# A change to a kernel

A Trainium2 kernel in Tile. Each change is traced through the code before it is run; then its result is given, and at the end why.

## The inputs

From the reference program:

~~~python
D_MODEL = 1024
BATCH = 1
SEQ = 512
DEPTH = 2
N_EVEN = (DEPTH + 1) // 2
N_ODD = DEPTH // 2
HEAD_DIM = 64
D_CONV_A = D_MODEL // 2
N_FOX_HEADS = (D_MODEL // 2) // HEAD_DIM
D_FOX = N_FOX_HEADS * HEAD_DIM
SHORT_CONV_WIDTH = 3
CONFORMER_CONV_WIDTH = 31
BLOCK_Q = 128
_FF_RAW = -(-8 * D_MODEL // 3)
D_FF = -(-_FF_RAW // 256) * 256
RMS_EPS = 1e-6
LN_EPS = 1e-5
OFF_GB = 0
OFF_GC = OFF_GB + D_CONV_A
OFF_XA = OFF_GC + D_CONV_A
OFF_Q = OFF_XA + D_CONV_A
OFF_K = OFF_Q + D_FOX
OFF_V = OFF_K + D_FOX
OFF_F = OFF_V + D_FOX
D_IN_EVEN = OFF_F + N_FOX_HEADS
kernel_name = "hybrid_shortconv_fox_conformer_swiglu"
_drawn_inputs = setup_inputs
def setup_inputs(seed: int = 0) -> dict:
    key = jax.random.key(seed)
    ks = jax.random.split(key, 20)
    f32 = jnp.float32
    nrm = lambda k, shape, s: (jax.random.normal(k, shape, f32) * s)
    gain = lambda k, shape: 1.0 + 0.05 * jax.random.normal(k, shape, f32)
    return {
        "x": jax.random.normal(ks[0], (BATCH, SEQ, D_MODEL), f32),
        "norm_mix_pre": gain(ks[1], (DEPTH, D_MODEL)),
        "norm_mix_post": gain(ks[2], (DEPTH, D_MODEL)),
        "norm_ffn_pre": gain(ks[3], (DEPTH, D_MODEL)),
        "norm_ffn_post": gain(ks[4], (DEPTH, D_MODEL)),
        "w_in": nrm(ks[5], (N_EVEN, D_MODEL, D_IN_EVEN), D_MODEL ** -0.5),
        "b_forget": 1.0 + 3.0 * jax.random.uniform(ks[6], (N_EVEN, N_FOX_HEADS), f32),
        "w_short_conv": nrm(ks[7], (N_EVEN, SHORT_CONV_WIDTH, D_CONV_A), SHORT_CONV_WIDTH ** -0.5),
        "w_out": nrm(ks[8], (N_EVEN, D_CONV_A + D_FOX, D_MODEL), (D_CONV_A + D_FOX) ** -0.5),
        "w_pw1": nrm(ks[9], (N_ODD, D_MODEL, 2 * D_MODEL), D_MODEL ** -0.5),
        "b_pw1": nrm(ks[10], (N_ODD, 2 * D_MODEL), 0.02),
        "w_dw": nrm(ks[11], (N_ODD, CONFORMER_CONV_WIDTH, D_MODEL), CONFORMER_CONV_WIDTH ** -0.5),
        "b_dw": nrm(ks[12], (N_ODD, D_MODEL), 0.02),
        "ln_g": gain(ks[13], (N_ODD, D_MODEL)),
        "ln_b": nrm(ks[14], (N_ODD, D_MODEL), 0.02),
        "w_pw2": nrm(ks[15], (N_ODD, D_MODEL, D_MODEL), D_MODEL ** -0.5),
        "b_pw2": nrm(ks[16], (N_ODD, D_MODEL), 0.02),
        "w_ffn_in": nrm(ks[17], (DEPTH, D_MODEL, 2 * D_FF), D_MODEL ** -0.5),
        "w_ffn_out": nrm(ks[18], (DEPTH, D_FF, D_MODEL), D_FF ** -0.5),
    }
def setup_inputs(seed=0):
    import zlib
    import numpy as np
    out = dict(_drawn_inputs(seed))
    spreads = {}
    factors = {'b_pw1': 4.777, 'ln_b': 5.17, 'b_pw2': 3.138}
    for name, (base, spread) in spreads.items():
        noise = np.random.default_rng([zlib.crc32(name.encode()), seed]).standard_normal(out[name].shape)
        drawn = base * np.exp(spread * noise) if base else spread * noise
        out[name] = __import__('jax').numpy.asarray(drawn.astype(out[name].dtype))
    for name, factor in factors.items():
        out[name] = (out[name] * factor).astype(out[name].dtype)
    return out
~~~

## The kernel

This version passes the check below. Lines that stand in the diff are not repeated here, as marked.

~~~python
import numpy as np
import concourse.bass as bass
import concourse.tile as tile
from concourse import mybir
from concourse.masks import make_identity
F32 = mybir.dt.float32
FR = mybir.dt.float32r
I32 = mybir.dt.int32
AF = mybir.ActivationFunctionType
ALU = mybir.AluOpType
AX = mybir.AxisListType
P = 128
T = 512
D = 1024
NK = D // P
NF = 22
HALF = NF // 2
TB = T // P
HT = T // 2
# ... lines 20 to 27 stand in the diff
NEG = -3.0e38
BANKS = {"g": 4, "s": 2, "p": 1, "o": 1}
V_MIX_PRE = 0
V_MIX_POST = V_MIX_PRE + 16
V_FFN_PRE = V_MIX_POST + 16
V_FFN_POST = V_FFN_PRE + 16
V_SC = V_FFN_POST + 16
V_PW1 = V_SC + 12
V_DW = V_PW1 + 16
V_BDW = V_DW + 8 * TAPS
V_LNG = V_BDW + 8
V_LNB = V_LNG + 8
V_PW2 = V_LNB + 8
V_BF = V_PW2 + 8
NV = V_BF + 1
def trunk(tc, x, vec, w_in, w_v, w_f, w_out, w_fi, w_fo, w_p1, w_p2, out):
    nc = tc.nc
    act = nc.scalar.activation
    tt = nc.vector.tensor_tensor
    ts = nc.vector.tensor_scalar
    stt = nc.vector.scalar_tensor_tensor
    mm = nc.tensor.matmul
    with tc.tile_pool(name="sb", bufs=1) as sb, tc.tile_pool(
        name="ps", bufs=1, space=bass.MemoryType.PSUM
    ) as pp, tc.tile_pool(name="dr", bufs=1, space=bass.MemoryType.DRAM) as dr:
        uid = [0]
        def alloc(tag, shape=(P, T), dt=F32, bufs=1):
            uid[0] += 1
            return sb.tile(list(shape), dt, name=f"{tag}_{uid[0]}", tag=tag, bufs=bufs)
        def psum(tag="g", shape=(P, T)):
            uid[0] += 1
            return pp.tile(list(shape), F32, name=f"p{tag}_{uid[0]}", tag=f"p{tag}", bufs=BANKS[tag])
# ... lines 60 to 100 stand in the diff
            cursor[0] += 1
            ensure(i + 1 + ahead)
            assert split[i][0] == name, (split[i][0], name)
            return split[i][1], split[i][2]
        def blk(w, i):
            return w[0][:, i * P : (i + 1) * P], w[1][:, i * P : (i + 1) * P]
        def mm3(ps, wt, xt, first, last):
            wh, wl = wt
            xh, xl = xt
            mm(ps, wh, xh, start=first, stop=False)
            mm(ps, wh, xl, start=False, stop=False)
            mm(ps, wl, xh, start=False, stop=last)
        ident = alloc("ident", (P, P), F32)
        make_identity(nc, ident)
# ... lines 115 to 123 stand in the diff
            u = alloc("st_u", (P, 4), F32, 3)[:, :n]
            ts(out=a, in0=sums, scalar1=scale, scalar2=eps, op0=ALU.mult, op1=ALU.add)
            ts(out=y.bitcast(I32), in0=a.bitcast(I32), scalar1=-0.5, scalar2=float(0x5F3759DF),
# ... lines 127 to 186 stand in the diff
            for k in range(NK):
                mm3(ps, blk(w, k), (xh[k], xl[k]), k == 0, k == NK - 1)
            return ps
        xa = []
        for i in range(4):
            ps = gemm("in")
            t = alloc(f"h{i}")
            tt(out=t, in0=ps, in1=R, op=ALU.mult)
            xa.append(t)
        cv = []
        for i in range(4):
            ps = gemm("in")
            u = slot(20 + i % 2, (P, T + PAD), F32)
            t = alloc("t", bufs=3)
# ... lines 201 to 221 stand in the diff
            for j in range(2):
                k = 2 * c + j
                wh, wl = w[0][:, j * T : (j + 1) * T], w[1][:, j * T : (j + 1) * T]
                for b in range(TB):
                    bs = slice(b * P, (b + 1) * P)
                    mm(pv[b], xh[k][:, bs], wh, start=k == 0, stop=False)
                    mm(pv[b], xh[k][:, bs], wl, start=False, stop=False)
                    mm(pv[b], xl[k][:, bs], wh, start=False, stop=k == NK - 1)
        v = []
        for b in range(TB):
            vh, vl = slot(8 + 2 * b), slot(9 + 2 * b)
# ... lines 233 to 261 stand in the diff
                ps = gemm("in")
                t = alloc("t", bufs=3)
                stt(out=t, in0=ps, scalar=0.125 if j == 0 else 1.0, in1=R, op0=ALU.mult, op1=ALU.mult)
                if i % 2:
                    th, tl = slot(16 + 2 * j), slot(17 + 2 * j)
                else:
                    th, tl = alloc(f"m{4 + 2 * j}", dt=FR), alloc(f"m{5 + 2 * j}", dt=FR)
                act(th, t, AF.Copy)
# ... lines 270 to 275 stand in the diff
            nbs, nms = [], []
            for e in range(2):
                hd = 2 * i + e
                nb = alloc(f"h{e}")
                nc.scalar.dma_start(nb, cdram[hd : hd + 1, :].partition_broadcast(P))
                nm = alloc(f"h{2 + e}")
                nc.gpsimd.affine_select(
                    out=nm.rearrange("p (b j) -> p b j", b=TB), in_=nb.rearrange("p (b j) -> p b j", b=TB),
                    compare_op=ALU.is_ge, fill=NEG, base=0, pattern=[[0, TB], [-1, P]], channel_multiplier=1)
                nbs.append(nb)
                nms.append(nm)
            def blocks(t, e, b):
                if e == 0:
                    return t.rearrange("p (r j) -> p r j", j=512)[:, 0 : b + 1, b * P : (b + 1) * P]
                return t.rearrange("p (r j) -> p r j", j=640)[:, 3 - b : 4, (b + 1) * P : (b + 2) * P]
            for b in range(TB):
                for e in range(2):
                    hd = 2 * i + e
                    rows = slice(e * HD, (e + 1) * HD)
                    n = (b + 1) * P
                    bs = slice(b * P, n)
                    ps = psum("s")
                    qh, ql = q[0][rows, bs], q[1][rows, bs]
                    mm(ps[:, :n], qh, k[0][rows, :n], start=True, stop=False)
                    mm(ps[:, :n], qh, k[1][rows, :n], start=False, stop=False)
                    mm(ps[:, :n], ql, k[0][rows, :n], start=False, stop=True)
                    s = alloc(f"h{4 + (2 * b + e) % 4}")
                    cc = ccol[:, b * NH + hd : b * NH + hd + 1]
                    if b:
                        stt(out=s[:, : b * P], in0=nbs[e][:, : b * P], scalar=cc, in1=ps[:, : b * P],
                            op0=ALU.add, op1=ALU.add)
                    stt(out=s[:, bs], in0=nms[e][:, bs], scalar=cc, in1=ps[:, bs], op0=ALU.add, op1=ALU.add)
                    mx = alloc("mx", (P, 1), F32, 4)
                    sm = alloc("sm", (P, 1), F32, 4)
# ... lines 310 to 316 stand in the diff
                        nc.tensor.transpose(pt[:, o * P : (o + 1) * P], s[:, c * P : (c + 1) * P], ident)
                    pv3 = pt[:, :n].rearrange("p (r j) -> p r j", j=P)
                    act(blocks(pth, e, b), pv3, AF.Copy)
                    tt(out=blocks(ptl, e, b), in0=pv3, in1=blocks(pth, e, b), op=ALU.subtract)
            ys = 16 if i == 3 else 20 + 2 * i
            yh, yl = slot(ys), slot(ys + 1)
            vs = slice(i * P, (i + 1) * P)
            for e in range(2):
                rows = slice(e * HD, (e + 1) * HD)
                po = psum("o")
                for c in range(TB):
                    o = 640 * c if e == 0 else 640 * (3 - c) + P * (c + 1)
                    n = T - c * P
                    mm3(po[:, c * P :], (v[c][0][:, vs], v[c][1][:, vs]),
                        (pth[:, o : o + n], ptl[:, o : o + n]), c == 0, c == TB - 1)
                act(yh[rows], po[rows], AF.Copy)
                tt(out=yl[rows], in0=po[rows], in1=yh[rows], op=ALU.subtract)
            y.append((yh, yl))
        prev = qk(0)
        for i in range(4):
            if i < 3:
# ... lines 338 to 367 stand in the diff
                ps = psum("g")
# ... lines 369 to 425 stand in the diff
                for j in range(2):
                    w = take(name)
                    g = psum("g")
                    for k in range(NK):
# ... lines 430 to 448 stand in the diff
                cs = slice(c0, c0 + cn)
                if p % HALF not in g or g[p % HALF][0] != p:
                    g[p % HALF] = (p, slot(2 * (p % HALF)), slot(2 * (p % HALF) + 1))
                _, gh, gl = g[p % HALF]
                tg = alloc("t", bufs=3)[:, :cn]
                tu = alloc("t", bufs=3)[:, :cn]
                tt(out=tg, in0=pg, in1=R[:, cs], op=ALU.mult)
                act(tg, tg, AF.Silu)
                tt(out=tu, in0=pu, in1=R[:, cs], op=ALU.mult)
# ... lines 458 to 490 stand in the diff
            uh = slot(22 + i % 2, (P, T + PAD))
            ul = slot(24 + i % 2, (P, T + PAD))
# ... lines 493 to 534 stand in the diff
                uu[p] = slot(20 + p % 2, (P, T + PAD), F32)
                nc.gpsimd.memset(uu[p][:, :PAD], 0.0)
            ta = alloc("t", bufs=3)[:, :cn]
            tg = alloc("t", bufs=3)[:, :cn]
            tt(out=tg, in0=pg, in1=R[:, cs], op=ALU.mult)
            act(tg, tg, AF.Sigmoid, bias=col(V_PW1 + 8 + p))
            tt(out=ta, in0=pa, in1=R[:, cs], op=ALU.mult)
            stt(out=uu[p][:, PAD + c0 : PAD + c0 + cn], in0=ta, scalar=col(V_PW1 + p), in1=tg,
# ... lines 543 to 590 stand in the diff
def _cols(v):
    return v.reshape(-1, P).T
def kernel(**inputs):
    import concourse.bacc as _bacc
    from concourse.bass_utils import run_bass_kernel_spmd as _run
    a = {k: np.asarray(v) for k, v in inputs.items()}
    nc = _bacc.Bacc("TRN2", target_bir_lowering=False, num_devices=1)
# ... lines 598 to 608 stand in the diff
        fi.append(t.reshape(P, 2, NF, NK, P).transpose(0, 2, 1, 3, 4))
        t = _tiles(a["w_ffn_out"][l])
        fo.append(t.reshape(P, NK, 2, HALF, P).transpose(0, 2, 1, 3, 4).reshape(P, 2, HALF, NK, P))
    p1 = _tiles(a["w_pw1"][0]).reshape(P, 2, NK, NK, P).transpose(0, 2, 1, 3, 4)
    sc = a["w_short_conv"][0].reshape(3, 4, P).transpose(2, 1, 0).reshape(P, 12)
    dw = a["w_dw"][0].reshape(TAPS, NK, P).transpose(2, 1, 0).reshape(P, NK * TAPS)
    bf = np.zeros((P, 1), a["b_forget"].dtype)
    bf[:NH, 0] = a["b_forget"][0]
    vec = np.concatenate(
        [_cols(a["norm_mix_pre"]), _cols(a["norm_mix_post"]), _cols(a["norm_ffn_pre"]), _cols(a["norm_ffn_post"]),
         sc, _cols(a["b_pw1"]), dw, _cols(a["b_dw"]), _cols(a["ln_g"]), _cols(a["ln_b"]), _cols(a["b_pw2"]), bf],
        axis=1)
    arrays = {
        "x": a["x"][0].T.reshape(NK, P, T).transpose(1, 0, 2),
        "vec": vec,
# ... lines 624 to 630 stand in the diff
        "w_p2": _tiles(a["w_pw2"][0]),
    }
    arrays = {k: np.ascontiguousarray(v) for k, v in arrays.items()}
    args = [
        nc.dram_tensor(k, v.shape, mybir.dt.from_np(v.dtype), kind="ExternalInput").ap() for k, v in arrays.items()
    ]
    args.append(nc.dram_tensor("out", (P, NK, T), F32, kind="ExternalOutput").ap())
    with tile.TileContext(nc) as tc:
        trunk(tc, *args)
    r = _run(nc, [arrays], core_ids=[0])
    return np.ascontiguousarray(r.results[0]["out"].transpose(1, 0, 2).reshape(D, T).T)[None]
~~~

## The check

Each version is built for the chip and then run in the instruction-level simulator with its race detector on. The run must end, and the outputs must be finite and agree with the reference within bounds. A version can fail by a data race, a semaphore race, a deadlock, NaN or inf, wrong values, a read of memory that it has not written, or a refusal by the build. The simulator fills memory that was never written with NaN and refuses most reads of bytes that still belong to an earlier tile. Tile gives a tile its slot at its first write; tiles of one tag take their slots in the order in which the code first writes them, while other ready work may be reordered; a deadlock over slots is found when the kernel is built.

## Change 1, to the kernel above

~~~diff
--- before.py
+++ after.py
@@ -20,8 +20,9 @@
 NH = 8
 HD = 64
 TAPS = 31
-PE_TAPS = (14, 14, 14, 14, 14, 14, 14, 20)
-SPLIT_TAPS = 20
+PE_TAPS = (14, 14, 14, 14, 14, 14, 16, 24)
+WIDE = 5
+WARM = 16
 PAD = TAPS - 1
 RMS_EPS = 1e-6
 LN_EPS = 1e-5
@@ -60,41 +61,52 @@
         def slot(i, shape=(P, T), dt=FR):
             return alloc(f"z{i}", shape, dt)
         chunks = []
-        def add(name, ap):
-            chunks.append((name, ap))
-        for m in range(12):
+        def add(name, ap, spare=None):
+            chunks.append((name, ap, spare))
+        for m in range(8):
             add("in", w_in[:, m])
         for c in range(4):
             add("v", w_v[:, 2 * c : 2 * c + 2])
-        for m in range(12, 20):
+        for m in range(8, 20):
             add("in", w_in[:, m])
-        for c in range(8):
-            add("out", w_out[:, c])
+        for m in range(NK):
+            add("out", w_out[:, m])
         def add_ffn(l):
             for hf in range(2):
                 for i in range(HALF):
                     for s in range(2):
-                        add("fi", w_fi[:, l, hf * HALF + i, s])
+                        add("fi", w_fi[:, l, hf * HALF + i, s], s if (hf, i) == (0, 0) else None)
                 for c in range(HALF):
                     add("fo", w_fo[:, l, hf, c])
         add_ffn(0)
         for i in range(NK):
             for s in range(2):
-                add("p1", w_p1[:, i, s])
+                add("p1", w_p1[:, i, s], s if i == 0 else None)
         for m in range(NK):
             add("p2", w_p2[:, m])
         add_ffn(1)
         split = []
         cursor = [0]
-        def ensure(n):
+        spares = [None]
+        def ensure(n, pieces=1):
             while len(split) < min(n, len(chunks)):
-                name, ap = chunks[len(split)]
+                name, ap, spare = chunks[len(split)]
                 raw = alloc("wr", (P, D), F32, 2)
-                nc.sync.dma_start(raw.rearrange("p (a b) -> p a b", a=ap.shape[1]), ap)
-                h = alloc("wh", (P, D), FR, 5)
-                l = alloc("wl", (P, D), FR, 5)
-                act(h, raw, AF.Copy)
-                tt(out=l, in0=raw, in1=h, op=ALU.subtract)
+                if spare is None:
+                    h = alloc("wh", (P, D), FR, 5)
+                    l = alloc("wl", (P, D), FR, 5)
+                else:
+                    if spare == 0:
+                        spares[0] = alloc("pth", (P, 2560), FR), alloc("ptl", (P, 2560), FR)
+                    h, l = (t[:, spare * D : (spare + 1) * D] for t in spares[0])
+                a = ap.shape[1]
+                r3 = raw.rearrange("p (a b) -> p a b", a=a)
+                for i in range(pieces):
+                    cs = slice(i * D // pieces, (i + 1) * D // pieces)
+                    ps = slice(i * a // pieces, (i + 1) * a // pieces)
+                    nc.sync.dma_start(r3[:, ps], ap[:, ps])
+                    act(h[:, cs], raw[:, cs], AF.Copy)
+                    tt(out=l[:, cs], in0=raw[:, cs], in1=h[:, cs], op=ALU.subtract)
                 split.append((name, h, l))
         def take(name, ahead=2):
             i = cursor[0]
@@ -115,9 +127,12 @@
         ones = alloc("ones", (P, P), F32)
         nc.vector.memset(ones, 1.0)
         vecs = alloc("vecs", (P, NV), F32)
-        nc.scalar.dma_start(vecs, vec)
         def col(i, n=1):
             return vecs[:, i : i + n]
+        def add_sums(ps, tile_, nb, first, last):
+            for j in range(nb):
+                mm(ps[:, j : j + 1], tile_[:, j * P : (j + 1) * P], ones[:, 0:1],
+                   start=first and j == 0, stop=last)
         def rsqrt_cols(sums, n, scale, eps):
             a = alloc("st_a", (P, 4), F32, 3)[:, :n]
             y = alloc("st_y", (P, 4), F32, 3)[:, :n]
@@ -127,60 +142,55 @@
                op0=ALU.mult, op1=ALU.add)
             ts(out=a, in0=a, scalar1=-0.5, scalar2=None, op0=ALU.mult)
             for _ in range(3):
-                tt(out=u, in0=y, in1=y, op=ALU.mult)
-                tt(out=u, in0=u, in1=a, op=ALU.mult)
-                stt(out=y, in0=u, scalar=1.5, in1=y, op0=ALU.add, op1=ALU.mult)
+                for j in range(n):
+                    c = slice(j, j + 1)
+                    stt(out=u[:, c], in0=y[:, c], scalar=a[:, c], in1=y[:, c], op0=ALU.mult, op1=ALU.mult)
+                for j in range(n):
+                    c = slice(j, j + 1)
+                    stt(out=y[:, c], in0=u[:, c], scalar=1.5, in1=y[:, c], op0=ALU.add, op1=ALU.mult)
             return y
-        def token_sums(acc, blocks):
-            ps = psum("s", (P, 4))
-            for j, b in enumerate(blocks):
-                mm(ps[:, j : j + 1], acc[:, b * P : (b + 1) * P], ones[:, 0:1], start=True, stop=True)
+        def spread(*cols):
+            ps = psum("s")
+            for j, c in enumerate(cols):
+                dg = alloc("dg", (P, P), F32, 2)
+                ts(out=dg, in0=ident, scalar1=c, scalar2=None, op0=ALU.mult)
+                mm(ps[:, j * P : (j + 1) * P], ones, dg, start=True, stop=True)
             return ps
-        def spread(cols, n, dst):
-            ps = psum("s")
-            for j in range(n):
-                dg = alloc("dg", (P, P), F32, 2)
-                ts(out=dg, in0=ident, scalar1=cols[:, j : j + 1], scalar2=None, op0=ALU.mult)
-                mm(ps[:, j * P : (j + 1) * P], ones, dg, start=True, stop=True)
-            act(dst, ps[:, : n * P], AF.Copy)
-        HB = ((0, 1), (2, 3))
-        def rms_spread(acc, hf, dst):
-            sums = token_sums(acc, HB[hf])
-            r = rsqrt_cols(sums[:, :2], 2, 1.0 / D, RMS_EPS)
-            spread(r, 2, dst)
-        def make_x(k, h, gcol, xh, xl, c0, cn, acc):
+        def each(t, n):
+            return [t[:, j : j + 1] for j in range(n)]
+        def make_x(k, h, gcol, xh, xl, c0, cn, sums):
             cs = slice(c0, c0 + cn)
             act(xh[:, cs], h[:, cs], AF.Copy, scale=gcol)
             stt(out=xl[:, cs], in0=h[:, cs], scalar=gcol, in1=xh[:, cs], op0=ALU.mult, op1=ALU.subtract)
-            if k == 0:
-                act(acc[:, cs], h[:, cs], AF.Square)
-            else:
-                sq = alloc("sq", (P, T), F32, 2)
-                act(sq[:, :cn], h[:, cs], AF.Square)
-                tt(out=acc[:, cs], in0=acc[:, cs], in1=sq[:, :cn], op=ALU.add)
-        ensure(1)
+            sq = alloc("sq", (P, T), F32, 2)
+            act(sq[:, :cn], h[:, cs], AF.Square)
+            add_sums(sums, sq, cn // P, k == 0, k == NK - 1)
         h = [alloc(f"h{k}") for k in range(NK)]
-        for k in range(NK):
+        nc.sync.dma_start(h[0], x[:, 0])
+        nc.scalar.dma_start(vecs, vec)
+        ensure(1, 4)
+        for k in range(1, NK):
             nc.sync.dma_start(h[k], x[:, k])
-        ensure(2)
         wf_raw = slot(24, (P, NK * NH), F32)
         nc.scalar.dma_start(wf_raw, w_f)
         wf = slot(25, (P, NK * NH)), slot(22, (P, NK * NH))
-        act(wf[0], wf_raw, AF.Copy)
-        tt(out=wf[1], in0=wf_raw, in1=wf[0], op=ALU.subtract)
         def x_tiles():
             return ([alloc(f"xh{k}", dt=FR) for k in range(NK)],
                     [alloc(f"xl{k}", dt=FR) for k in range(NK)])
+        warm = psum("o")
+        for _ in range(WARM):
+            mm(warm[:, :P], ones, ones, start=True, stop=True)
         xh, xl = x_tiles()
-        acc = alloc("acc", bufs=2)
+        sums = psum("p", (P, 4))
         for k in range(NK):
-            make_x(k, h[k], col(V_MIX_PRE + k), xh[k], xl[k], 0, T, acc)
-        R = alloc("R", bufs=1)
+            make_x(k, h[k], col(V_MIX_PRE + k), xh[k], xl[k], 0, T, sums)
+        act(wf[0], wf_raw, AF.Copy)
+        tt(out=wf[1], in0=wf_raw, in1=wf[0], op=ALU.subtract)
+        R = alloc("R")
         rcol = alloc("rcol", (P, 4), F32)
-        sums = token_sums(acc, range(4))
-        r4 = rsqrt_cols(sums[:, :4], 4, 1.0 / D, RMS_EPS)
+        r4 = rsqrt_cols(sums, 4, 1.0 / D, RMS_EPS)
         nc.vector.tensor_copy(rcol, r4)
-        spread(r4, 4, R)
+        act(R, spread(*each(rcol, 4)), AF.Copy)
         def gemm(name):
             w = take(name)
             ps = psum("g")
@@ -201,21 +211,34 @@
             nc.gpsimd.memset(u[:, :2], 0.0)
             tt(out=t, in0=ps, in1=R, op=ALU.mult)
             tt(out=u[:, 2 : T + 2], in0=t, in1=xa[i], op=ALU.mult)
-            c = alloc(f"h{4 + i}")
+            c = alloc(f"m{i}")
             ts(out=c, in0=u[:, 0:T], scalar1=col(V_SC + 3 * i), scalar2=None, op0=ALU.mult)
             stt(out=c, in0=u[:, 1 : T + 1], scalar=col(V_SC + 3 * i + 1), in1=c, op0=ALU.mult, op1=ALU.add)
             stt(out=c, in0=u[:, 2 : T + 2], scalar=col(V_SC + 3 * i + 2), in1=c, op0=ALU.mult, op1=ALU.add)
             cv.append(c)
-        y = []
-        for i in range(4):
-            ps = gemm("in")
-            t = alloc("t", bufs=3)
-            tt(out=t, in0=ps, in1=R, op=ALU.mult)
-            tt(out=t, in0=t, in1=cv[i], op=ALU.mult)
-            yh, yl = slot(2 * i), slot(2 * i + 1)
-            act(yh, t, AF.Copy)
-            tt(out=yl, in0=t, in1=yh, op=ALU.subtract)
-            y.append((yh, yl))
+        pf = psum("p")
+        for k in range(NK):
+            ws = slice(k * NH, (k + 1) * NH)
+            mm3(pf[:NH], (wf[0][:, ws], wf[1][:, ws]), (xh[k], xl[k]), k == 0, k == NK - 1)
+        z = slot(16, (NH, T), F32)
+        e = slot(17, (NH, T), F32)
+        tt(out=z, in0=pf[:NH], in1=R[:NH], op=ALU.mult)
+        ts(out=z, in0=z, scalar1=vecs[:NH, V_BF : V_BF + 1], scalar2=None, op0=ALU.add)
+        stt(out=e, in0=z, scalar=-1.0, in1=z, op0=ALU.mult, op1=ALU.max)
+        act(e, e, AF.Exp, scale=-1.0)
+        act(e, e, AF.Ln, bias=1.0)
+        stt(out=z, in0=z, scalar=0.0, in1=e, op0=ALU.min, op1=ALU.subtract)
+        cf = slot(18, (NH, T), F32)
+        nc.vector.tensor_tensor_scan(out=cf, data0=z, data1=z, initial=0.0, op0=ALU.add, op1=ALU.bypass)
+        ncf = slot(19, (NH, T), F32)
+        ts(out=ncf, in0=cf, scalar1=-1.0, scalar2=None, op0=ALU.mult)
+        cdram = dr.tile([NH, T], F32, name="cdram")
+        nc.sync.dma_start(cdram, ncf)
+        pt = psum("p")
+        for b in range(TB):
+            nc.tensor.transpose(pt[:, b * NH : (b + 1) * NH], cf[:, b * P : (b + 1) * P], ident[:NH, :NH])
+        ccol = alloc("ccol", (P, TB * NH), F32)
+        nc.vector.tensor_copy(ccol, pt[:, : TB * NH])
         pv = [psum("g") for _ in range(TB)]
         for c in range(4):
             w = take("v")
@@ -233,29 +256,6 @@
             act(vh, pv[b], AF.Copy, scale=rcol[:, b : b + 1])
             stt(out=vl, in0=pv[b], scalar=rcol[:, b : b + 1], in1=vh, op0=ALU.mult, op1=ALU.subtract)
             v.append((vh, vl))
-        pf = psum("p")
-        for k in range(NK):
-            ws = slice(k * NH, (k + 1) * NH)
-            mm3(pf[:NH], (wf[0][:, ws], wf[1][:, ws]), (xh[k], xl[k]), k == 0, k == NK - 1)
-        z = slot(20, (NH, T), F32)
-        e = slot(21, (NH, T), F32)
-        tt(out=z, in0=pf[:NH], in1=R[:NH], op=ALU.mult)
-        ts(out=z, in0=z, scalar1=vecs[:NH, V_BF : V_BF + 1], scalar2=None, op0=ALU.add)
-        stt(out=e, in0=z, scalar=-1.0, in1=z, op0=ALU.mult, op1=ALU.max)
-        act(e, e, AF.Exp, scale=-1.0)
-        act(e, e, AF.Ln, bias=1.0)
-        stt(out=z, in0=z, scalar=0.0, in1=e, op0=ALU.min, op1=ALU.subtract)
-        cf = slot(23, (NH, T), F32)
-        nc.vector.tensor_tensor_scan(out=cf, data0=z, data1=z, initial=0.0, op0=ALU.add, op1=ALU.bypass)
-        ncf = slot(21, (NH, T), F32)
-        ts(out=ncf, in0=cf, scalar1=-1.0, scalar2=None, op0=ALU.mult)
-        cdram = dr.tile([NH, T], F32, name="cdram")
-        nc.sync.dma_start(cdram, ncf)
-        pt = psum("p")
-        for b in range(TB):
-            nc.tensor.transpose(pt[:, b * NH : (b + 1) * NH], cf[:, b * P : (b + 1) * P], ident[:NH, :NH])
-        ccol = alloc("ccol", (P, TB * NH), F32)
-        nc.vector.tensor_copy(ccol, pt[:, : TB * NH])
         def qk(i):
             res = []
             for j in range(2):
@@ -270,6 +270,7 @@
                 tt(out=tl, in0=t, in1=th, op=ALU.subtract)
                 res.append((th, tl))
             return res
+        y = []
         def attend(i, q, k):
             pth = alloc("pth", (P, 2560), FR)
             ptl = alloc("ptl", (P, 2560), FR)
@@ -310,7 +311,7 @@
                     nc.vector.tensor_reduce(out=mx, in_=s[:, :n], axis=AX.X, op=ALU.max, negate=True)
                     act(s[:, :n], s[:, :n], AF.Exp, bias=mx, accum_out=sm)
                     nc.vector.reciprocal(out=sm, in_=sm)
-                    ts(out=s[:, :n], in0=s[:, :n], scalar1=sm, scalar2=None, op0=ALU.mult)
+                    act(s[:, :n], s[:, :n], AF.Copy, scale=sm)
                     pt = psum("p")
                     for c in range(b + 1):
                         o = c if e == 0 else b - c
@@ -338,30 +339,73 @@
                 nxt = qk(i + 1)
             attend(i, *prev)
             prev = nxt
-        def boundary(li, s, macc, hin, gpost, gpre):
-            nh = [None] * NK
-            xs = x_tiles() if gpre is not None else None
-            a2 = alloc("acc", bufs=2) if gpre is not None else None
-            def post(hf):
-                rp = alloc("rp", (P, HT), F32, 2)
-                rms_spread(macc, hf, rp)
+        ya = []
+        for i in range(4):
+            ps = gemm("in")
+            t = alloc("t", bufs=3)
+            tt(out=t, in0=ps, in1=R, op=ALU.mult)
+            tt(out=t, in0=t, in1=cv[i], op=ALU.mult)
+            yh, yl = slot(2 * i), slot(2 * i + 1)
+            act(yh, t, AF.Copy)
+            tt(out=yl, in0=t, in1=yh, op=ALU.subtract)
+            ya.append((yh, yl))
+        y = ya + y
+        HB = ((0, 1), (2, 3))
+        class Boundary:
+            def __init__(self, gpost, gpre, bias=None):
+                self.gpost, self.gpre, self.bias = gpost, gpre, bias
+                self.s = [alloc(f"m{m}") for m in range(NK)]
+                self.sums = {}
+                self.seen = {}
+                self.x = x_tiles() if gpre is not None else None
+                self.R = alloc("R") if gpre is not None else None
+            def start(self):
+                for hf in range(2):
+                    self.sums[hf] = psum("po"[hf], (P, 2))
+                    self.seen[hf] = 0
+            def squares(self, src, c0, cn):
+                sq = alloc("sq", (P, T), F32, 2)
+                act(sq[:, :cn], src, AF.Square, **self.extra)
+                for hf in range(2):
+                    lo, hi = max(c0, hf * HT), min(c0 + cn, (hf + 1) * HT)
+                    if lo < hi:
+                        add_sums(self.sums[hf], sq[:, lo - c0 : hi - c0], 2, self.seen[hf] == 0,
+                                 self.seen[hf] == NK - 1)
+                        self.seen[hf] += 1
+            def evict(self, m, ps, c0, cn, part=None):
+                cs = slice(c0, c0 + cn)
+                self.extra = {} if self.bias is None else {"bias": col(self.bias + m)}
+                if part is not None:
+                    tt(out=self.s[m][:, cs], in0=ps, in1=part[:, cs], op=ALU.add)
+                    self.squares(self.s[m][:, cs], c0, cn)
+                else:
+                    self.squares(ps, c0, cn)
+                    if self.bias is None:
+                        act(self.s[m][:, cs], ps, AF.Copy)
+                    else:
+                        act(self.s[m][:, cs], ps, AF.Identity, bias=col(self.bias + m))
+            def finish(self, hf):
                 cs = slice(hf * HT, (hf + 1) * HT)
+                r = rsqrt_cols(self.sums[hf], 2, 1.0 / D, RMS_EPS)
+                rp = spread(*each(r, 2))[:, :HT]
+                if self.x is not None:
+                    pre = psum("po"[hf], (P, 2))
                 for k in range(NK):
-                    t = alloc("t", bufs=3)
-                    stt(out=t[:, :HT], in0=s[k][:, cs], scalar=col(gpost + k), in1=rp, op0=ALU.mult, op1=ALU.mult)
-                    tt(out=hin[k][:, cs], in0=hin[k][:, cs], in1=t[:, :HT], op=ALU.add)
-                    if gpre is None:
-                        nc.sync.dma_start(out[:, k, cs], hin[k][:, cs])
+                    t = alloc("tb", (P, HT), F32, 2)
+                    stt(out=t, in0=self.s[k][:, cs], scalar=col(self.gpost + k), in1=rp, op0=ALU.mult, op1=ALU.mult)
+                    tt(out=hin[k][:, cs], in0=hin[k][:, cs], in1=t, op=ALU.add)
+                    if self.x is None:
+                        (nc.sync if k % 2 else nc.scalar).dma_start(out[:, k, cs], hin[k][:, cs])
                     else:
-                        make_x(k, hin[k], col(gpre + k), xs[0][k], xs[1][k], hf * HT, HT, a2)
-            return post, xs, a2
-        def out_gemm(name, nk, rhs, evict, wide, tail_hook, first=0):
+                        make_x(k, hin[k], col(self.gpre + k), self.x[0][k], self.x[1][k], hf * HT, HT, pre)
+                if self.x is not None:
+                    r = rsqrt_cols(pre, 2, 1.0 / D, RMS_EPS)
+                    act(self.R[:, cs], spread(*each(r, 2))[:, :HT], AF.Copy)
+        def out_gemm(name, nk, rhs, evict, first, wide, finish, extra=None):
             store = {}
             def wb(i):
                 c = i // 8
                 if c not in store:
-                    for o in [o for o in store if o < c - 5]:
-                        del store[o]
                     store[c] = take(name)
                 return blk(store[c], i % 8)
             for m in range(first, wide):
@@ -369,57 +413,38 @@
                 for k in range(nk):
                     mm3(ps, wb((m - first) * nk + k), rhs[k], k == 0, k == nk - 1)
                 evict(m, ps, 0, T)
-            rest = range(wide, NK)
+            if wide == NK:
+                return
+            for i in range((wide - first) * nk, (NK - first) * nk):
+                wb(i)
+            ensure(cursor[0] + 4)
             for hf in range(2):
                 cs = slice(hf * HT, (hf + 1) * HT)
-                for m in rest:
+                for m in range(wide, NK):
                     ps = psum("g")
                     for k in range(nk):
                         mm3(ps[:, :HT], wb((m - first) * nk + k), (rhs[k][0][:, cs], rhs[k][1][:, cs]),
-                            k == 0, k == nk - 1)
+                            k == 0, k == nk - 1 and extra is None)
+                    if extra is not None:
+                        for j in range(2):
+                            mm(ps[:, :HT], eye, extra[m][j][:, cs], start=False, stop=j == 1)
                     evict(m, ps[:, :HT], hf * HT, HT)
-                if rest:
-                    tail_hook(hf)
-        def evictor(s, part, bias, macc):
-            def evict(m, ps, c0, cn):
-                cs = slice(c0, c0 + cn)
-                if part is not None:
-                    tt(out=s[m][:, cs], in0=ps, in1=part[m][:, cs], op=ALU.add)
-                else:
-                    act(s[m][:, cs], ps, AF.Identity, bias=col(bias + m))
-                if m == 0:
-                    act(macc[:, cs], s[m][:, cs], AF.Square)
-                else:
-                    sq = alloc("sq", (P, T), F32, 2)
-                    act(sq[:, :cn], s[m][:, cs], AF.Square)
-                    tt(out=macc[:, cs], in0=macc[:, cs], in1=sq[:, :cn], op=ALU.add)
-            return evict
-        def pair_gemm(name, npair, evict, pre):
-            (xh, xl), acc = pre
-            R = alloc("R", bufs=1)
-            w4 = [take(name, 0) for _ in range(4)]
-            banks = {}
-            for hf in range(2):
-                cs = slice(hf * HT, (hf + 1) * HT)
-                pb = [psum("g", (P, 2, HT)) for _ in range(2)]
+                finish(hf)
+        def half_quads(w4, xt, hf, evict):
+            cs = slice(hf * HT, (hf + 1) * HT)
+            pb = [psum("g", (P, 2, HT)) for _ in range(2)]
+            for lo in range(2):
                 for k in range(NK):
                     for m in range(4):
-                        mm3(pb[m // 2][:, m % 2], blk(w4[m], k), (xh[k][:, cs], xl[k][:, cs]),
-                            k == 0 and m % 2 == 0, k == NK - 1 and m % 2 == 1)
-                rms_spread(acc, hf, R[:, cs])
-                for p in range(2):
-                    evict(p, pb[p][:, 0], pb[p][:, 1], R, hf * HT, HT)
-            for p in range(2, npair):
-                ps = []
-                for j in range(2):
-                    w = take(name)
-                    g = psum("g")
-                    for k in range(NK):
-                        mm3(g, blk(w, k), (xh[k], xl[k]), k == 0, k == NK - 1)
-                    ps.append(g)
-                evict(p, ps[0], ps[1], R, 0, T)
-            return R
-        def more_pairs(name, xt, R, lo, hi, evict):
+                        wh, wl = blk(w4[m], k)
+                        ps = pb[m // 2][:, m % 2]
+                        if lo == 0:
+                            mm(ps, wh, xt[0][k][:, cs], start=k == 0 and m % 2 == 0, stop=False)
+                            mm(ps, wl, xt[0][k][:, cs], start=False, stop=False)
+                        else:
+                            mm(ps, wh, xt[1][k][:, cs], start=False, stop=k == NK - 1 and m % 2 == 1)
+            evict(pb, hf * HT, HT)
+        def pairs(name, xt, R, lo, hi, evict):
             xh, xl = xt
             for p in range(lo, hi):
                 ps = []
@@ -430,19 +455,21 @@
                         mm3(g, blk(w, k), (xh[k], xl[k]), k == 0, k == NK - 1)
                     ps.append(g)
                 evict(p, ps[0], ps[1], R, 0, T)
-        def out_partial(name, nk, rhs):
-            part = [alloc(f"m{m}") for m in range(NK)]
-            def evict(m, ps, c0, cn):
-                act(part[m][:, c0 : c0 + cn], ps, AF.Copy)
-            out_gemm(name, nk, rhs, evict, NK, None)
-            return part
-        part = out_partial("out", 4, y[:4])
+        def first_pairs(name, bd, evict):
+            w4 = [take(name, 0) for _ in range(4)]
+            def ev(pb, c0, cn):
+                for p in range(2):
+                    evict(p, pb[p][:, 0], pb[p][:, 1], bd.R, c0, cn)
+            for hf in range(2):
+                half_quads(w4, bd.x, hf, ev)
+        eye = alloc("eye", (P, P), FR)
+        act(eye, ident, AF.Copy)
         hin = [alloc(f"h{k}") for k in range(NK)]
         for k in range(NK):
             nc.gpsimd.dma_start(hin[k], x[:, k])
-        macc = alloc("acc", bufs=2)
-        post, xs, a2 = boundary(0, part, macc, hin, V_MIX_POST, V_FFN_PRE)
-        out_gemm("out", 4, y[4:], evictor(part, part, None, macc), 0, post)
+        bd = Boundary(V_MIX_POST, V_FFN_PRE)
+        bd.start()
+        out_gemm("out", NK, y, bd.evict, 0, 4, bd.finish)
         def ffn(pre, gpost, gpre):
             g = {}
             def evict(p, pg, pu, R, c0, cn):
@@ -458,33 +485,41 @@
                 tt(out=tu, in0=tu, in1=tg, op=ALU.mult)
                 act(gh[:, cs], tu, AF.Copy)
                 tt(out=gl[:, cs], in0=tu, in1=gh[:, cs], op=ALU.subtract)
-            R = pair_gemm("fi", HALF, evict, pre)
-            part = out_partial("fo", HALF, [g[i][1:] for i in range(HALF)])
-            more_pairs("fi", pre[0], R, HALF, NF, evict)
-            macc = alloc("acc", bufs=2)
-            post, xs, a2 = boundary(0, part, macc, hin, gpost, gpre)
-            out_gemm("fo", HALF, [g[i][1:] for i in range(HALF)], evictor(part, part, None, macc), 5, post)
-            return xs, a2
-        pre = ffn((xs, a2), V_FFN_POST, V_MIX_PRE + 8)
+            first_pairs("fi", pre, evict)
+            pairs("fi", pre.x, pre.R, 2, HALF, evict)
+            part = {m: alloc(f"m{m}") for m in range(WIDE)}
+            back = {}
+            for n, m in enumerate(range(WIDE, NK)):
+                tags = ((22, 23), (24, 25), None)[n]
+                back[m] = tuple(slot(t) for t in tags) if tags else tuple(alloc(f"pp{j}", dt=FR) for j in range(2))
+            def keep(m, ps, c0, cn):
+                if m < WIDE:
+                    act(part[m], ps, AF.Copy)
+                else:
+                    act(back[m][0], ps, AF.Copy)
+                    tt(out=back[m][1], in0=ps, in1=back[m][0], op=ALU.subtract)
+            out_gemm("fo", HALF, [g[i][1:] for i in range(HALF)], keep, 0, NK, None)
+            pairs("fi", pre.x, pre.R, HALF, NF, evict)
+            bd = Boundary(gpost, gpre)
+            bd.start()
+            def done(m, ps, c0, cn):
+                bd.evict(m, ps, c0, cn, part.get(m))
+            out_gemm("fo", HALF, [g[i][1:] for i in range(HALF)], done, 0, WIDE, bd.finish, back)
+            return bd
+        bd = ffn(bd, V_FFN_POST, V_MIX_PRE + 8)
         vt = []
         uu = {}
-        wsh, wsl = slot(16, (P, NK * SPLIT_TAPS)), slot(17, (P, NK * SPLIT_TAPS))
-        for i in range(NK):
-            ss = slice(i * SPLIT_TAPS, (i + 1) * SPLIT_TAPS)
-            act(wsh[:, ss], col(V_DW + i * TAPS, SPLIT_TAPS), AF.Copy)
-            tt(out=wsl[:, ss], in0=col(V_DW + i * TAPS, SPLIT_TAPS), in1=wsh[:, ss], op=ALU.subtract)
+        wsh, wsl = slot(16, (P, NK * TAPS)), slot(17, (P, NK * TAPS))
+        act(wsh, col(V_DW, NK * TAPS), AF.Copy)
+        tt(out=wsl, in0=col(V_DW, NK * TAPS), in1=wsh, op=ALU.subtract)
         wsh, wsl = wsh.bitcast(F32), wsl.bitcast(F32)
-        lacc = alloc("acc", bufs=2)
-        lacc2 = alloc("acc", bufs=2)
-        mean = alloc("m4")
-        def square_add(k, cs):
-            n = cs.stop - cs.start
-            if k == 0:
-                act(lacc2[:, cs], vt[k][:, cs], AF.Square)
-            else:
-                sq = alloc("sq", (P, T), F32, 2)[:, :n]
-                act(sq, vt[k][:, cs], AF.Square)
-                tt(out=lacc2[:, cs], in0=lacc2[:, cs], in1=sq, op=ALU.add)
+        lsum = psum("s", (P, TB))
+        lsq = []
+        def squares(k, hf):
+            cs = slice(hf * HT, (hf + 1) * HT)
+            sq = alloc("sq", (P, T), F32, 2)[:, :HT]
+            act(sq, vt[k][:, cs], AF.Square)
+            add_sums(lsq[hf], sq, 2, k == 0, k == NK - 1)
         def conv(i):
             u = uu[i]
             npe = PE_TAPS[i]
@@ -493,42 +528,44 @@
             act(uh, u, AF.Copy)
             tt(out=ul, in0=u, in1=uh, op=ALU.subtract)
             pc = psum("po"[i % 2])
+            nbig = 20 if i % 2 else 0
             if i % 2:
                 big = alloc("pth", (P, 2560), FR), alloc("ptl", (P, 2560), FR)
             for j in range(npe):
-                if i % 2:
+                if j < nbig:
                     dh, dl = (b[:, j * P : (j + 1) * P] for b in big)
                 else:
-                    if j % 4 == 0:
-                        quad = slot(8 + j // 2), slot(9 + j // 2)
-                    dh, dl = (b[:, (j % 4) * P : (j % 4 + 1) * P] for b in quad)
-                jj = i * SPLIT_TAPS + j
+                    q = j - nbig
+                    if q % 4 == 0:
+                        quad = slot(8 + q // 2 % 8), slot(9 + q // 2 % 8)
+                    dh, dl = (b[:, (q % 4) * P : (q % 4 + 1) * P] for b in quad)
+                jj = i * TAPS + j
                 act(dh, ident, AF.Copy, scale=wsh[:, jj : jj + 1])
                 act(dl, ident, AF.Copy, scale=wsl[:, jj : jj + 1])
                 mm3(pc, (dh, dl), (uh[:, j : j + T], ul[:, j : j + T]), j == 0, j == npe - 1)
+            c = alloc(f"z{i}")
             a = [alloc(f"m{2 * (i % 2)}"), alloc(f"m{2 * (i % 2) + 1}")]
             for n, j in enumerate(range(npe, TAPS)):
                 w = col(V_DW + i * TAPS + j)
                 if n < 2:
-                    ts(out=a[n], in0=u[:, j : j + T], scalar1=w, scalar2=None, op0=ALU.mult)
+                    bias = {"scalar2": col(V_BDW + i), "op1": ALU.add} if n == 0 else {"scalar2": None}
+                    ts(out=a[n], in0=u[:, j : j + T], scalar1=w, op0=ALU.mult, **bias)
                 else:
                     stt(out=a[n % 2], in0=u[:, j : j + T], scalar=w, in1=a[n % 2], op0=ALU.mult, op1=ALU.add)
-            c = alloc(f"z{i}")
-            tt(out=a[0], in0=a[0], in1=a[1], op=ALU.add)
-            stt(out=c, in0=pc, scalar=col(V_BDW + i), in1=a[0], op0=ALU.add, op1=ALU.add)
+            if npe < TAPS - 1:
+                tt(out=a[0], in0=a[0], in1=a[1], op=ALU.add)
+            if npe < TAPS:
+                tt(out=c, in0=pc, in1=a[0], op=ALU.add)
+            else:
+                act(c, pc, AF.Identity, bias=col(V_BDW + i))
             vt.append(c)
-            if i == 1:
-                tt(out=lacc, in0=vt[0], in1=c, op=ALU.add)
-            elif 1 < i < NK - 1:
-                tt(out=lacc, in0=lacc, in1=c, op=ALU.add)
+            if i < NK - 1:
+                add_sums(lsum, c, TB, i == 0, i == NK - 2)
             if i == NK - 2:
-                sums = token_sums(lacc, range(TB))
                 mc = alloc("st_m", (P, 4), F32, 2)
-                ts(out=mc, in0=sums, scalar1=1.0 / (D - P), scalar2=None, op0=ALU.mult)
-                spread(mc, TB, mean)
-                for k in range(NK - 1):
-                    tt(out=vt[k], in0=vt[k], in1=mean, op=ALU.subtract)
-                    square_add(k, slice(0, T))
+                ts(out=mc, in0=lsum, scalar1=1.0 / (D - P), scalar2=None, op0=ALU.mult)
+                mean.append(spread(*each(mc, TB)))
+        mean = []
         def glu(p, pa, pg, R, c0, cn):
             cs = slice(c0, c0 + cn)
             if p not in uu:
@@ -543,48 +580,46 @@
                 op0=ALU.add, op1=ALU.mult)
             if c0 + cn == T:
                 conv(p)
-        pair_gemm("p1", NK, glu, pre)
-        yh, yl = x_tiles()
+        first_pairs("p1", bd, glu)
+        pairs("p1", bd.x, bd.R, 2, NK, glu)
+        lsq.extend(psum("g", (P, 2)) for _ in range(2))
+        for k in range(NK - 1):
+            tt(out=vt[k], in0=vt[k], in1=mean[0], op=ALU.subtract)
+            for hf in range(2):
+                squares(k, hf)
+        yt = x_tiles()
         k = NK - 1
-        rs = [alloc("R", bufs=1), alloc("m5")]
         for hf in range(2):
             cs = slice(hf * HT, (hf + 1) * HT)
-            tt(out=vt[k][:, cs], in0=vt[k][:, cs], in1=mean[:, cs], op=ALU.subtract)
-            square_add(k, cs)
-            sums = token_sums(vt[k], HB[hf])
+            tt(out=vt[k][:, cs], in0=vt[k][:, cs], in1=mean[0][:, cs], op=ALU.subtract)
+            squares(k, hf)
+            sums = psum("p", (P, 2))
+            add_sums(sums, vt[k][:, cs], 2, True, True)
             dm = alloc("st_m", (P, 4), F32, 2)[:, :2]
             d2 = alloc("st_d", (P, 4), F32, 2)[:, :2]
-            ts(out=dm, in0=sums[:, :2], scalar1=-1.0 / D, scalar2=None, op0=ALU.mult)
+            ts(out=dm, in0=sums, scalar1=-1.0 / D, scalar2=None, op0=ALU.mult)
             tt(out=d2, in0=dm, in1=dm, op=ALU.mult)
-            sums = token_sums(lacc2, HB[hf])
-            stt(out=d2, in0=sums[:, :2], scalar=1.0 / D, in1=d2, op0=ALU.mult, op1=ALU.subtract)
+            stt(out=d2, in0=lsq[hf], scalar=1.0 / D, in1=d2, op0=ALU.mult, op1=ALU.subtract)
             r = rsqrt_cols(d2, 2, 1.0, LN_EPS)
             tt(out=dm, in0=dm, in1=r, op=ALU.mult)
-            spread(r, 2, rs[0][:, cs])
-            spread(dm, 2, rs[1][:, cs])
+            rs = spread(*each(r, 2), *each(dm, 2))
             for k2 in range(NK):
                 t = alloc("t", bufs=3)[:, :HT]
-                tt(out=t, in0=vt[k2][:, cs], in1=rs[0][:, cs], op=ALU.mult)
-                tt(out=t, in0=t, in1=rs[1][:, cs], op=ALU.add)
+                tt(out=t, in0=vt[k2][:, cs], in1=rs[:, :HT], op=ALU.mult)
+                tt(out=t, in0=t, in1=rs[:, HT:], op=ALU.add)
                 act(t, t, AF.Silu, scale=col(V_LNG + k2), bias=col(V_LNB + k2))
-                act(yh[k2][:, cs], t, AF.Copy)
-                tt(out=yl[k2][:, cs], in0=t, in1=yh[k2][:, cs], op=ALU.subtract)
-        s = [alloc(f"m{m}") for m in range(NK)]
-        macc = alloc("acc", bufs=2)
-        post, xs, a2 = boundary(1, s, macc, hin, V_MIX_POST + 8, V_FFN_PRE + 8)
-        ev = evictor(s, None, V_PW2, macc)
+                act(yt[0][k2][:, cs], t, AF.Copy)
+                tt(out=yt[1][k2][:, cs], in0=t, in1=yt[0][k2][:, cs], op=ALU.subtract)
+        bd = Boundary(V_MIX_POST + 8, V_FFN_PRE + 8, V_PW2)
+        bd.start()
         w4 = [take("p2", 0) for _ in range(4)]
+        def ev4(pb, c0, cn):
+            for m in range(4):
+                bd.evict(m, pb[m // 2][:, m % 2], c0, cn)
         for hf in range(2):
-            cs = slice(hf * HT, (hf + 1) * HT)
-            pb = [psum("g", (P, 2, HT)) for _ in range(2)]
-            for k in range(NK):
-                for m in range(4):
-                    mm3(pb[m // 2][:, m % 2], blk(w4[m], k), (yh[k][:, cs], yl[k][:, cs]),
-                        k == 0 and m % 2 == 0, k == NK - 1 and m % 2 == 1)
-            for m in range(4):
-                ev(m, pb[m // 2][:, m % 2], hf * HT, HT)
-        out_gemm("p2", NK, list(zip(yh, yl)), ev, 4, post, 4)
-        ffn((xs, a2), V_FFN_POST + 8, None)
+            half_quads(w4, yt, hf, ev4)
+        out_gemm("p2", NK, list(zip(*yt)), bd.evict, 4, 4, bd.finish)
+        ffn(bd, V_FFN_POST + 8, None)
 def _tiles(w, order=None):
     k, m = w.shape
     return w.reshape(k // P, P, m // P, P).transpose(1, 2, 0, 3)
@@ -598,11 +633,10 @@
     win = a["w_in"][0]
     gb, gc, xa = (_tiles(win[:, i * 512 : (i + 1) * 512]) for i in range(3))
     q, k = (_tiles(win[:, 1536 + i * 512 : 2048 + i * 512]) for i in range(2))
-    order = [xa[:, i] for i in range(4)] + [gc[:, i] for i in range(4)] + [gb[:, i] for i in range(4)]
+    order = [xa[:, i] for i in range(4)] + [gc[:, i] for i in range(4)]
     for i in range(4):
         order += [q[:, i], k[:, i]]
-    wo = _tiles(a["w_out"][0])
-    wo = wo.reshape(P, 4, 2, 2, 4, P).transpose(0, 3, 1, 2, 4, 5).reshape(P, 8, 8, P)
+    order += [gb[:, i] for i in range(4)]
     fi, fo = [], []
     for l in range(2):
         t = _tiles(a["w_ffn_in"][l])
@@ -624,7 +658,7 @@
         "w_in": np.stack(order, axis=1),
         "w_v": win[:, 2560:3072].reshape(NK, P, 512).transpose(1, 0, 2),
         "w_f": win[:, 3072:].reshape(NK, P, NH).transpose(1, 0, 2).reshape(P, NK * NH),
-        "w_out": wo,
+        "w_out": _tiles(a["w_out"][0]),
         "w_fi": np.stack(fi, axis=1),
         "w_fo": np.stack(fo, axis=1),
         "w_p1": p1,
~~~

### Trace

1. Hunks in order.
 - Constants: PE_TAPS rises to 16 and 24 at the end; WIDE=5 and WARM=16 are new.
 - Weight stream: `w_in` is reordered, a `spare` field puts some chunks in `pth`/`ptl`, and `ensure` gains `pieces`.
 - Statistics: `add_sums` accumulates token sums in PSUM, replacing the `acc` tiles; `spread` returns a PSUM tile (tag `ps`).
 - Start: DMA order, 16 warm matmuls in bank `o`, `R` single.
 - `cv` moves to tags `m0..m3`; the forget block moves up; the gate gemm moves after attention.
 - `Boundary` replaces `boundary`/`evictor`: tags `m0..m7`, `xh`/`xl`, `R`, banks `p`, `o`, `s`.
 - `out_gemm` gains `finish` and `extra`; `half_quads`, `pairs`, `first_pairs` and `eye` appear.
 - `ffn`: `part` on `m0..m4`, `back` on z22..z25 and `pp0/pp1`.
 - Conv: `wsh` width 248, quad slots, bias folded into the first vector tap (n=0), `lsum`, `lsq`, `mean` in PSUM.
 - Host: `w_in` order and `w_out` layout.

2. Weight order. The chunks are 8 `in`, 4 `v`, 12 `in`, 8 `out`. The host order is xa 4, gc 4, then q,k pairs 8, then gb 4. Takes run xa 4, cv 4, v 4, qk 8, gate 4, which matches. `"w_out": _tiles(...)` gives (P, 8, 8, P), and `out_gemm("out", NK, y, ...)` takes chunk m for output m with 8 k blocks; `y = ya + y` has 4+4 entries in row order. This closes.

3. Does `add_sums` keep its groups? For nb=4, k=0: j=0 has start, which clears the bits of the bank; j=1..3 lack start and overwrite on clear bits, as the Trainium skill's PSUM page states. At k=1 all four columns accumulate, and k=7 stops. In `Boundary.squares` with wide=4, m=0..3 bring `seen` to 4 for both halves, and the half passes bring each to 8; `last` is at seen==7. The two halves sit in separate banks `p` and `o`. The starts are sound.

4. PSUM tags in `finish`. `rp` takes one `s` bank and the R spread the other; `pre = psum("po"[hf])` follows `sums[hf]`, whose last reader is `rsqrt_cols`, earlier in the code. `stt(... in0=self.s[k], in1=rp)` has one PSUM tensor input, so it is legal. `lsum` and `mean` hold both `s` banks only between conv(6)'s `ts` and its spread; `rs` later takes the bank of `lsum`. `lsq` holds two of four `g` banks after the last pair. No cycle appears there.

5. Conv slots. For i=6, npe=16, nbig=0: q=0,4,8,12 gives slots 8/9, 10/11, 12/13, 14/15. For i=7, npe=24, nbig=20: j=20..23 gives q=0..3 in 8/9. The widest use of `big` is 20*128=2560, exactly its width. The bias enters once, at n=0, since npe is always below 31. These close.

6. Spares and the ring of 5. At the `out` tail `wb` holds four `out` chunks; `take` has already put fi0 and fi1 in `pth`/`ptl`, and `ensure(cursor[0] + 4)` adds fi2, fi3 in `wh`/`wl`. fi3 needs a sixth slot, freed by the tail matmuls, which do not depend on fi3. In the FFN tail, blocks 55..87 are chunks 6..10, five held; the next ring chunk likewise waits on matmuls that are ready. No loop is forced.

7. p2: `yt` and `bd.x` share `xh`/`xl`, each with one slot. `finish(0)` writes new `xh` while hf=1 still reads `yt`. Can hf=1 proceed? Its matmuls need only weights, `yt` and `g` banks. Its `sq` tiles come after those of `finish(0)`, which depend on `hin`, not on `xh`: `act(sq[:, :cn], h[:, cs], AF.Square)`. Other ready work may be reordered, so `yt` can drain and the writes can follow.

8. The `m` tags in `ffn`. `part = {m: alloc(f"m{m}") for m in range(WIDE)}` creates five tiles on m0..m4, written by `act(part[m], ps, AF.Copy)` in the first half of the FFN. `alloc` has `bufs=1`, so each tag has one slot. Next comes `bd = Boundary(gpost, gpre)`, whose constructor runs `self.s = [alloc(f"m{m}") for m in range(NK)]`, which makes another tile on each of m0..m7.
 Then `done` calls `bd.evict(m, ps, c0, cn, part.get(m))`. For m=0: `tt(out=self.s[m][:, cs], in0=ps, in1=part[:, cs], op=ALU.add)`.

9. Question: can `self.s[0]` obtain its slot? This `tt` is its first write, so the slot of m0 must be free before it issues. The slot belongs to `part[0]`, whose release depends on all of its accessors, and its last accessor is this same `tt`, through `in1`. The instruction waits for a release that waits for the instruction.
 Are they perhaps the same tile? The removed code passed `evictor(part, part, None, macc)`, one object as both; the new code never hands `part` to `Boundary`, and each `alloc` call takes a fresh `uid` name. They are distinct tiles.
 Can reordering help? No other instruction can supply the read of `part[0]`. m=1..4 repeat the same cycle; m=5..7 have `part.get(m)` equal to None and are free, since `back` goes through `eye` matmuls.

10. Does it occur earlier? The first `Boundary(V_MIX_POST, V_FFN_PRE)` takes m0..m7 after `cv` (m0..m3) and the q/k tiles, which were read earlier, and its `evict` has part=None, so it builds. The first `ffn` then takes m0..m4 for `part` after `finish(1)` reads the old `s`. So the cycle is first met in layer 0's second FFN half, at m=0.

11. Remaining places: `act(src, Square, bias=col)` adds the bias before squaring, matching the Identity eviction. `eye` and `back` are both FR, and the eye matmuls end with stop at j==1. `hin` is bound before any `finish` runs. Space: `acc` (4 KiB) and `rp` (2 KiB) go; `tb` 2 KiB, `pp` 4 KiB and `eye` 0.5 KiB come, a small growth.

12. Weighing: the self-dependence on the single slot of m0 holds on every schedule, and a slot deadlock is found when the kernel is built, before any value is computed. The forecast is a deadlock, at the first `tt` of `evict` with a `part` argument.

Verdict before the run: it deadlocks (chance of passing: 7 in 100).

### Result

The version deadlocked.

~~~text
DeadlockException: Deadlock detected!
Tile z16_1024_5519 (needed by I-5521, InstActivation from kernel.py::513) is waiting for a slot of tag 'z16' of pool 'sb' (bufs=1); all of that tag's slots are held by z16_852_4563.
Tile z20_1029_5622 (needed by I-5623, InstMemset from kernel.py::573) is waiting for a slot of tag 'z20' of pool 'sb' (bufs=1); all of that tag's slots are held by z20_876_4707.
Tile z21_1032_5630 (needed by I-5631, InstMemset from kernel.py::573) is waiting for a slot of tag 'z21' of pool 'sb' (bufs=1); all of that tag's slots are held by z21_877_4708.
Tile m0_880_4717 (needed by I-4790, InstTensorTensor from kernel.py::379) is waiting for a slot of tag 'm0' of pool 'sb' (bufs=1); all of that tag's slots are held by m0_696_3565.
Tile m1_881_4718 (needed by I-4837, InstTensorTensor from kernel.py::379) is waiting for a slot of tag 'm1' of pool 'sb' (bufs=1); all of that tag's slots are held by m1_697_3566.
Tile m2_882_4719 (needed by I-4890, InstTensorTensor from kernel.py::379) is waiting for a slot of tag 'm2' of pool 'sb' (bufs=1); all of that tag's slots are held by m2_698_3567.
Tile wh_942_4998 (needed by I-5001, InstActivation from kernel.py::108) is waiting for a slot of tag 'wh' of pool 'sb' (bufs=5); all of that tag's slots are held by wh_922_4852, wh_925_4882, wh_930_4920, wh_935_4958, wh_939_4992.
Tile pg_933_4944 (needed by I-4945, InstMatmult from kernel.py::122) is waiting for a slot of tag 'pg' of pool 'ps' (bufs=4); all of that tag's slots are held by pg_907_4744, pg_915_4797, pg_920_4844, pg_928_4897.
Tile m3_883_4720 (needed by I-4937, InstTensorTensor from kernel.py::379) is waiting for a slot of tag 'm3' of pool 'sb' (bufs=1); all of that tag's slots are held by m3_699_3568.
Tile wr_951_5019 (needed by I-5022, InstDMACopy from kernel.py::107) is waiting for a slot of tag 'wr' of pool 'sb' (bufs=2); all of that tag's slots are held by wr_941_4997, wr_948_5013.
[cut]
~~~

## Why change 1 failed

Another version passed the same check. Against the failing version:

~~~diff
--- before.py
+++ after.py
@@ -132,7 +132,7 @@
         def add_sums(ps, tile_, nb, first, last):
             for j in range(nb):
                 mm(ps[:, j : j + 1], tile_[:, j * P : (j + 1) * P], ones[:, 0:1],
-                   start=first and j == 0, stop=last)
+                   start=first and j == 0, stop=last and j == nb - 1)
         def rsqrt_cols(sums, n, scale, eps):
             a = alloc("st_a", (P, 4), F32, 3)[:, :n]
             y = alloc("st_y", (P, 4), F32, 3)[:, :n]
@@ -352,9 +352,9 @@
         y = ya + y
         HB = ((0, 1), (2, 3))
         class Boundary:
-            def __init__(self, gpost, gpre, bias=None):
+            def __init__(self, gpost, gpre, bias=None, kept=()):
                 self.gpost, self.gpre, self.bias = gpost, gpre, bias
-                self.s = [alloc(f"m{m}") for m in range(NK)]
+                self.s = list(kept) + [alloc(f"m{m}") for m in range(len(kept), NK)]
                 self.sums = {}
                 self.seen = {}
                 self.x = x_tiles() if gpre is not None else None
@@ -500,7 +500,7 @@
                     tt(out=back[m][1], in0=ps, in1=back[m][0], op=ALU.subtract)
             out_gemm("fo", HALF, [g[i][1:] for i in range(HALF)], keep, 0, NK, None)
             pairs("fi", pre.x, pre.R, HALF, NF, evict)
-            bd = Boundary(gpost, gpre)
+            bd = Boundary(gpost, gpre, kept=part.values())
             bd.start()
             def done(m, ps, c0, cn):
                 bd.evict(m, ps, c0, cn, part.get(m))
~~~

Each tag `m0` to `m4` has one slot, because `alloc` defaults to `bufs=1`. In `ffn`, `part = {m: alloc(f"m{m}") for m in range(WIDE)}` fills those slots through `act(part[m], ps, AF.Copy)`. Then `bd = Boundary(gpost, gpre)` creates new tiles on the same tags in `self.s = [alloc(f"m{m}") for m in range(NK)]`.

The eviction `tt(out=self.s[m][:, cs], in0=ps, in1=part[:, cs], op=ALU.add)` is the first write of `self.s[m]` and the last read of `part[m]`. It needs a slot that is released only after it has run itself. The message shows this for `m0` to `m3`: `m0_880_4717`, needed by the InstTensorTensor I-4790, waits on `m0_696_3565`, likely `part[0]`. The list is cut before any line for `m4`. The lines for `pg`, `wh`, `wr`, `z16`, `z20` and `z21` are likely work queued behind it.

The deciding rule is Tile's: a tile gets its slot at its first write, and a slot frees only after every access to the old tile. The parent kernel was safe because `evictor(part, part, None, macc)` used one list as destination and addend. The repair passes `kept=part.values()` and builds `self.s` from it, so the add is in place again, which cures the cycle.

On a chip. The build stops while the instructions are being ordered, so no program exists and nothing reaches a chip.

The trace in hindsight. Step 9 decided it, after step 8 had shown two allocations per tag: the `tt` that first writes `self.s[0]` also makes the last read of `part[0]`. Step 10 put the stop in the first `ffn` at m=0, and the printed waits, `m0` needed by an InstTensorTensor, fit that.

Step 4 is false where it says "`lsum` and `mean` hold both `s` banks only between conv(6)'s `ts` and its spread". `mean` is first written by the spread's matmul, which reads `dg`, made from `mc`, the output of that `ts`. That `ts` is the last read of `lsum`, so `lsum` is finished before `mean` starts.

The recounts in steps 5 and 6 hold: 20*128=2560, and blocks 55 to 87 are chunks 6 to 10. This result does not test step 7, but the passing version still shares those tags between `yt` and `bd.x`.

To carry over. When a change gives an in-place accumulation a separate destination, check whether source and destination share a tag with one slot. If the destination's first write is also the source's last read, the build deadlocks.
